# A change to a kernel

A Trainium2 kernel in raw Bass. Each change is traced through the code before it is run; then its result is given, and at the end why.

## The inputs

From the reference program:

~~~python
D_MODEL = 1024
BATCH = 1
SEQ = 256
DEPTH = 2
HEAD_DIM = 64
MLA_HEADS = 8
MLA_Q_RANK = 256
MLA_KV_RANK = 128
MLA_NOPE = 64
MLA_ROPE = 32
MLA_V = 64
DSA_HEADS = 4
IDX_HEADS = 8
IDX_DIM = 32
DSA_TOPK_MAX = 256
DIL_CONFIGS = ((128, 1), (512, 4), (2048, 16))
DIL_HEADS = 4
MIX_WIDTH = (MLA_HEADS + DSA_HEADS + DIL_HEADS) * HEAD_DIM
ROPE_THETA = 500000.0
ROT_HEAD_DIMS = HEAD_DIM // 4
ROT_IDX_DIMS = IDX_DIM // 4
Q_BLOCK = 128
N_GROUPS = 4
EXPERTS_PER_GROUP = 8
TOP_K_IN_GROUP = 2
EXPERT_HIDDEN = 256
DEEPNORM_ALPHA = (2.0 * DEPTH) ** 0.25
DEEPNORM_BETA = (8.0 * DEPTH) ** -0.25
LN_EPS = 1e-5
RMS_EPS = 1e-6
NEG_INF = -1e30
IN_SPLITS = (MLA_Q_RANK, MLA_KV_RANK, MLA_ROPE,
             DSA_HEADS * HEAD_DIM, HEAD_DIM, HEAD_DIM,
             IDX_HEADS * IDX_DIM, IDX_DIM, IDX_HEADS,
             3 * len(DIL_CONFIGS) * DIL_HEADS * HEAD_DIM)
IN_COLS = sum(IN_SPLITS)
GRID_W = 64
CTX_LEN = 256
N_MIXERS = 3
D_FF = 4 * D_MODEL
GLA_HEADS = 4
def setup_inputs(seed=0):
    out = dict(first_inputs(seed))
    for name, value in second_inputs(seed + 1).items():
        if name != "x":
            out[name + "_2"] = value
    return out
def setup_inputs(seed=0):
    import zlib
    import numpy as np
    out = dict(_drawn_inputs(seed))
    spreads = {}
    factors = {'mla_q_norm': 8.0,
     'mla_kv_norm': 8.0,
     'router_group_b': 8.0,
     'router_expert_b': 7.84,
     'gla_b_a2_2': 5.053,
     'gla_norm_2': 23.309,
     'ssd_conv_b_2': 8.0,
     'ssd_d_2': 8.0,
     'ssd_norm_2': 27.277}
    for name, (base, spread) in spreads.items():
        noise = np.random.default_rng([zlib.crc32(name.encode()), seed]).standard_normal(out[name].shape)
        drawn = base * np.exp(spread * noise) if base else spread * noise
        out[name] = __import__('jax').numpy.asarray(drawn.astype(out[name].dtype))
    for name, factor in factors.items():
        out[name] = (out[name] * factor).astype(out[name].dtype)
    return out
~~~

## The kernel

This version passes the check below. Parts that the changes do not touch are left out, as marked.

~~~python
import math
from contextlib import ExitStack
import numpy as np
import concourse.bass as bass
from concourse import mybir
F32 = mybir.dt.float32
F32R = mybir.dt.float32r
I32 = mybir.dt.int32
ALU = mybir.AluOpType
ACT = mybir.ActivationFunctionType
AX = mybir.AxisListType.X
P = 128
D = 1024
KT = D // P
SEQ = 256
# ... lines 16 to 18 left out
LN_EPS, RMS_EPS = 1e-5, 1e-6
# ... lines 20 to 27 left out
CHUNK = 512
# ... lines 29 to 76 left out
def bc(ap, axis, n):
    v = ap.unsqueeze(axis)
    shape = list(v.shape)
    shape[axis] = n
    return v.broadcast_to(shape)
class Ring:
    def __init__(self, full, empty):
        self.full, self.empty = full, empty
        self.uses = [0] * 8
        self.at = {}
    def plan(self, key, bank):
        self.at[key] = (bank, self.uses[bank])
        self.uses[bank] += 1
    def bank(self, key):
        return self.at[key][0]
    def claim(self, eng, key, l=0, step=0):
        b, i = self.at[key]
        eng.wait_ge(self.empty[b], l * self.uses[b] + (i + 1) + step)
    def filled(self, eng, key, l=0, step=0):
        b, i = self.at[key]
        eng.wait_ge(self.full[b], l * self.uses[b] + (i + 2) + step)
    def read(self, eng, key, l=0, step=0):
        b, i = self.at[key]
        eng.wait_ge(self.empty[b], l * self.uses[b] + (i + 2) + step)
    def fill_done(self, ins, key):
        ins.then_inc(self.full[self.at[key][0]], 1)
    def read_done(self, ins, key):
        ins.then_inc(self.empty[self.at[key][0]], 1)
def plan_block1(full, empty):
    r = Ring(full, empty)
    keys = [("xT", t, h) for t in range(TT) for h in range(2)]
# ... lines 108 to 153 left out
def block1(nc, io, c, X, dram_ada):
    with ExitStack() as ctx:
        place = [ctx]
        def sb(name, shape, dt=F32):
            return place[0].enter_context(nc.sbuf_tensor(name, shape, dt))
        def sem(name):
            return ctx.enter_context(nc.semaphore(name))
        ident, tab = c["ident"], c["tab"]
        bank = c["banks"]
# ... lines 163 to 169 left out
        ST = sb("ST", [P, 64])
# ... lines 171 to 173 left out
        BN = sb("BN", [P, TT, 2, 6])
        MV = sb("MV", [P, TT, 2])
        LN = sb("LN", [P, 2, D])
        RC = sb("RC", [P, MC_COLS])
# ... lines 178 to 189 left out
        DMASK = sb("DMASK", [P, 3 * P])
# ... lines 191 to 224 left out
        empty = [sem(f"a_empty{b}") for b in range(8)]
# ... lines 226 to 228 left out
        landed = [sem(f"a_{k}_weights_landed") for k in pieces]
# ... lines 230 to 233 left out
        ln_in = sem("a_ln_params")
# ... lines 235 to 244 left out
        sq_in, sq_out = sem("a_var"), sem("a_std")
# ... lines 246 to 388 left out
            def turn(l, key, blocks, step=P):
                r.claim(pe, key, l)
                pe.nop(nofuse=True)
                for j, src in enumerate(blocks):
                    m = src.shape[1]
                    last = nc.tensor.transpose(bank[r.bank(key)][0:m, j * P:(j + 1) * P], src, ident[:])
                r.fill_done(last, key)
# ... lines 396 to 684 left out
            def copy(l, key, dst, src, func=ACT.Copy):
                r.filled(act, key, l)
                r.read_done(nc.scalar.activation(dst, src, func), key)
# ... lines 688 to 795 left out
                def turned(q):
                    key = ("hT", q)
                    copy(l, key, H[q // MQ][:], bank[r.bank(key)][:, 0:2 * P].rearrange("p (f n) -> p f n", f=2))
# ... lines 799 to 1151 left out
def setup(nc, io, c, X):
    ident, snake, ramp, tab = c["ident"], c["snake"], c["ramp"], c["tab"]
    with ExitStack() as ctx:
        def sb(name, shape, dt=F32):
            return ctx.enter_context(nc.sbuf_tensor(name, shape, dt))
# ... lines 1157 to 1212 left out
def constants(nc, ctx):
    def sb(name, shape):
        return ctx.enter_context(nc.sbuf_tensor(name, shape, F32))
    c = {"ident": sb("ident", [P, P]), "snake": sb("snake_perm", [P, P]), "ramp": sb("ramp", [P, 8]),
         "tab": sb("tab", [P, 2, TT, NFREQ]), "cond": sb("cond", [P, KT, 32]), "acols": sb("acols", [P, DEPTH, 4, KT, 2])}
    c["banks"] = [ctx.enter_context(nc.psum_tensor(f"bank{b}", [P, 512], F32)) for b in range(8)]
    return c
SLOTS = 2
NEGCLAMP = 43.0
GH, GK, GV, GR = 4, 128, 256, 16
# ... lines 1223 to 1227 left out
SDI, SH, SG_, SR_, SN = 2048, 32, 8, 4, 128
SCONV = 5
S_X, S_B, S_C, S_DT = 2048, 4096, 5120, 6144
# ... lines 1231 to 1234 left out
        self.src, self.width, self.last = src, width, last
NB = 8
# ... lines 1237 to 1242 stand in the diff
        if b + 1 < NB:
            out += [("f1", b + 1, j) for j in range(4)]
        out += [("f2", b, n, kp) for n in range(2) for kp in range(2)]
    return out
def plan_block2(full, empty):
    r = Ring(full, empty)
# ... lines 1249 to 1254 stand in the diff
        for kind, b, *rest in mlp_steps():
            if kind == "f1":
# ... lines 1257 to 1264 left out
    def along(what, n, ts):
        return [(what, n, t) for t in ts]
# ... lines 1267 to 1272 left out
    keys += along("gv", 0, range(4)) + head_pre(0) + along("gv", 1, range(4)) + head_states(0) + head_pre(1)
# ... lines 1274 to 1284 stand in the diff
            conv += [("cum",), ("cd",)]
# ... lines 1286 to 1297 left out
    for g in range(SG_):
# ... lines 1299 to 1303 left out
        if g >= 1:
# ... lines 1305 to 1311 stand in the diff
    return r
def plan_chunks(io):
    def cols(name, c0, c1, r0=0, lead=0):
        w = io[name][lead]
        return w[r0:r0 + D, c0:c1].rearrange("(k p) n -> p k n", p=P)
    out = {}
    def add(key, src, last):
        out[key] = Stage(src, src.shape[2], last)
    def ffn(i):
        nt = 4 if i == 0 else 2
        for q, (kind, b, *rest) in enumerate(mlp_steps()):
            if q % 4 == 0:
                split = 64 * i + q + 4
                if kind == "f1":
                    add(("f1", i, b), cols("ffn_w1_2", b * CHUNK, (b + 1) * CHUNK, lead=i), split)
                else:
                    add(("f2", i, b), io["ffn_w2_2"][i, b * CHUNK:(b + 1) * CHUNK, :].rearrange("(k p) n -> p k n", p=P), split)
# ... lines 1329 to 1331 left out
    for what, c0 in (("gv", 2 * GDK), ("gg", 2 * GDK + GDV)):
        for n in range(2):
            add((what, n), cols("gla_w_in_2", c0 + n * CHUNK, c0 + (n + 1) * CHUNK), (what, n, 3))
# ... lines 1335 to 1341 stand in the diff
        add(("sz", n), cols("ssd_w_in_2", n * CHUNK, (n + 1) * CHUNK), ("sz", 2 * n + 1))
# ... lines 1343 to 1347 left out
def block2_constants():
# ... lines 1349 to 1351 left out
    first = np.ones(512, np.float32)
# ... lines 1353 to 1357 left out
def block2(nc, io, c, XA, dram_cum, dram_ada):
    with ExitStack() as ctx:
        def sb(name, shape, dt=F32):
            return ctx.enter_context(nc.sbuf_tensor(name, shape, dt))
        def sem(name):
            return ctx.enter_context(nc.semaphore(name))
        ident, snake, bank = c["ident"], c["snake"], c["banks"]
        with ExitStack() as low:
            XLO = low.enter_context(nc.sbuf_tensor("XLO", [P, KT, 2 * SEQ], F32R))
            WLO = low.enter_context(nc.sbuf_tensor("WLO", [P, SLOTS, KT, CHUNK], F32R))
        UT = sb("UT", [P, KT, 2 * SEQ])
        W = sb("W", [P, SLOTS, KT, CHUNK])
        MB = sb("MB", [P, 2, 2, D])
        LNP = sb("LNP", [P, 2, D])
# ... lines 1372 to 1377 stand in the diff
        ST = sb("ST2", [P, 96])
        BN = sb("BN2", [P, 4, 2, 6])
        MV = sb("MV2", [P, 4, 2])
        ARENA = 26624
# ... lines 1382 to 1389 stand in the diff
            HF = ml("MHF", [P, 512], F32)
            TMPF = ml("TMPF", [P, 2, 512], F32)
        with ExitStack() as conv:
            for name, n in (("ahead_of_XHI", 14336), ("XHI", 4096), ("ahead_of_PHI", 5120), ("PHI", 3072)):
                part = conv.enter_context(nc.sbuf_tensor(name, [P, n], F32R))
                if name == "XHI":
                    XHI = part[:].rearrange("p (k n) -> p k n", k=KT)
            PHI = part[:].rearrange("p (b k n) -> p b k n", b=3, k=KT)
        A_ = sb("ARENA", [P, ARENA])
# ... lines 1399 to 1406 left out
        V = carve(4096).rearrange("p (t n) -> p t n", t=4)
        G = carve(4096).rearrange("p (t n) -> p t n", t=4)
# ... lines 1409 to 1414 left out
        S = carve(512).rearrange("p (z n) -> p z n", z=2)
# ... lines 1416 to 1434 left out
        SEGD = carve(2048).rearrange("p (j z h n) -> p j z h n", j=2, z=2, h=4)
# ... lines 1436 to 1441 stand in the diff
        ACC = A_[:, o + 1040:o + 2064].rearrange("p (b s n) -> p b s n", b=2, s=2)
# ... lines 1443 to 1449 stand in the diff
        WST = sb("WST", [P, 2, 64])
        EC = sb("EC", [P, 2, 64])
        NCUM = sb("NCUM", [P, 2, 64])
        DROW = sb("DROW", [P, 3, 64])
        full = [sem(f"b_full{b}") for b in range(8)]
        empty = [sem(f"b_empty{b}") for b in range(8)]
# ... lines 1456 to 1458 left out
        number = {k: n for n, k in enumerate(order)}
        landed = [sem(f"b_weights_landed{s}") for s in range(SLOTS)]
        part_done = sem("b_partial_chunk_used")
        partial = [k for k in order if chunks[k].last is None]
        hi_done, lo_done = sem("b_pieces_high"), sem("b_pieces_low")
        sum_used = sem("b_sum_pieces_used")
        ul_done = sem("b_x_low_part")
        conv_hi, conv_lo = sem("b_conv_weights_high"), sem("b_conv_weights_low")
        x_low = sem("b_mixer_x_low")
# ... lines 1468 to 1471 left out
        ln_in = sem("b_ln_params")
        conv_in = sem("b_conv_rows")
# ... lines 1474 to 1478 left out
        cbc_in = [sem(f"b_cum_spread{s}") for s in range(2)]
# ... lines 1480 to 1485 stand in the diff
        w2_zero = sem("b_gate_weights_cleared")
# ... lines 1487 to 1492 left out
        pads = sem("b_conv_pads")
# ... lines 1494 to 1502 left out
        STEPS_F = mlp_steps()
        def rows_view(slot):
            return W[:, slot].rearrange("p k n -> p (k n)").rearrange("p (k n) -> p k n", k=4)
        def piece_src(i, q):
            kind, b, *rest = STEPS_F[q]
            slot = number[(kind, i, b)] % SLOTS
            if kind == "f1":
                return W[:, slot, :, rest[0] * P:(rest[0] + 1) * P]
            return rows_view(slot)[:, 2 * rest[1]:2 * rest[1] + 2, rest[0] * CHUNK:(rest[0] + 1) * CHUNK]
        def piece_view(ring, q):
            k = 8 if STEPS_F[q][0] == "f1" else 2
            return ring[q % PIECES][:].rearrange("p (k n) -> p k n", k=k)
# ... lines 1515 to 1527 left out
        def _(sp):
# ... lines 1529 to 1531 left out
            for n, key in enumerate(order):
                if n >= SLOTS:
# ... lines 1534 to 1536 left out
                    elif isinstance(chunks[old].last, int):
                        sp.wait_ge(lo_done, chunks[old].last)
                    else:
                        r.filled(sp, chunks[old].last)
                for half in range(2):
                    if key[0] == "f2":
                        dst = rows_view(n % SLOTS)[:, 2 * half:2 * half + 2, :]
                        src = chunks[key].src[:, 2 * half:2 * half + 2, :]
                    else:
                        dst = W[:, n % SLOTS, 4 * half:4 * half + 4, 0:chunks[key].width]
                        src = chunks[key].src[:, 4 * half:4 * half + 4, :]
                    sp.dma_start(dst, src).then_inc(landed[n % SLOTS], 16)
        @block.gpsimd
        def _(pool):
            pool.wait_ge(start, 1)
            pool.dma_start(GB2[:], io["gla_b_a2_2"][0].rearrange("z (h p) -> p (z h)", p=P), allow_slow_non_contiguous=True).then_inc(rows_in, 16)
            pool.dma_start(TRI, io["tri"]).then_inc(w2_in, 16)
            pool.dma_start(RST, io["restart"].partition_broadcast(P)).then_inc(w2_in, 16)
            pool.dma_start(XA[:, 2:4, :], io["ctx_2"][0].rearrange("(t p) n -> p t n", p=P)).then_inc(w2_in, 16)
            pool.dma_start(NEGM[:], io["neg"]).then_inc(w2_in, 16)
# ... lines 1557 to 1568 stand in the diff
            ln_load(0, 0)
            gains_load(0)
            pool.wait_ge(w2_zero, 1)
# ... lines 1572 to 1579 stand in the diff
            pool.dma_start(DROW[:, 0, :], io["ssd_dt_bias_2"].rearrange("a z h -> a (z h)")[0, :].partition_broadcast(P)).then_inc(ssd_in, 16)
# ... lines 1581 to 1589 stand in the diff
            pool.wait_ge(xd_rdy, NX + 2 * SG_)
# ... lines 1591 to 1599 left out
        def _(pe):
            pe.wait_ge(start, 1)
            def weights(key):
                n = number[key]
                pe.wait_ge(landed[n % SLOTS], 32 * (n // SLOTS + 1))
                return W[:, n % SLOTS]
            def mm(key, cols, lhs, rhs, start=True, stop=True, rows=P):
                return nc.tensor.matmul(bank[r.bank(key)][0:rows, cols[0]:cols[1]], lhs, rhs, start=start, stop=stop)
            def turn(key, j, src):
                m = src.shape[1]
                k = src.shape[0]
                return nc.tensor.transpose(bank[r.bank(key)][0:m, j * P:j * P + k], src, ident[0:k, 0:k])
            def turned(tag, src, nt, snaked, ready=None):
                for k in range(KT):
                    key = ("uT", tag, k)
                    r.claim(pe, key)
                    if ready is not None:
                        ready(k)
                    for t in range(nt):
                        if snaked and t < 2:
                            last = mm(key, (t * P, (t + 1) * P), src(t, k), snake[:])
                        else:
                            last = turn(key, t, src(t, k))
# ... lines 1623 to 1628 stand in the diff
                for k in range(KT):
                    r.read(pe, ("uT", tag, k))
# ... lines 1631 to 1635 left out
            def along(key, w, t, width):
                r.claim(pe, key)
# ... lines 1638 to 1647 stand in the diff
                    if kind == "f1":
# ... lines 1649 to 1654 stand in the diff
                        continue
                    n, kp = rest
# ... lines 1657 to 1660 left out
                    for t in range(nt):
                        key = ("f2", i, b if nt == 4 else NB - 1, n, t)
                        first = kp == 0 and (nt == 4 or b == 0)
# ... lines 1664 to 1677 left out
            await_turned("m0")
# ... lines 1679 to 1768 left out
            turned("o0", out_tile, 4, True, lambda k: pe.wait_ge(o_rdy, 1 if k < KT // 2 else 2))
            await_turned("o0")
            for n in range(2):
# ... lines 1772 to 1790 stand in the diff
                key = ("cum",)
                r.claim(pe, key)
# ... lines 1793 to 1804 left out
                r.claim(pe, key)
                for z in range(2):
# ... lines 1807 to 1813 stand in the diff
                if m < NX + 2 * SG_:
# ... lines 1815 to 1909 left out
            r.claim(pe, key)
# ... lines 1911 to 1917 stand in the diff
            def copy(key, dst, src, func=ACT.Copy, **kw):
                r.filled(act, key)
                r.read_done(nc.scalar.activation(dst, src, func, **kw), key)
            def turned(tag, nt, lay, kind):
                for k in range(KT):
                    key = ("uT", tag, k)
                    b = bank[r.bank(key)]
                    r.filled(act, key)
                    if kind is None:
                        last = nc.scalar.activation(UT[:, k, 0:nt * P], b[:, 0:nt * P], ACT.Copy)
                    else:
                        for s in range(nt // 2):
# ... lines 1930 to 1947 stand in the diff
                    if q >= PIECES:
                        piece_used(act, i, q - PIECES)
                    nc.scalar.activation(piece_view(WPH, q), piece_src(i, q), ACT.Copy).then_inc(hi_done, 1)
            def std(n, a, b):
                act.wait_ge(sq_in, n)
                nc.scalar.activation(ST[:, 16 + a:16 + b], ST[:, a:b], ACT.Sqrt).then_inc(sq_out, 1)
# ... lines 1954 to 1960 left out
            for h in range(GH):
                nc.scalar.activation(LSG[:, h, :], LSG[:, h, :], ACT.Ln, bias=1.0).then_inc(lsg_out, 1)
# ... lines 1963 to 1999 left out
            std(1, 0, 8)
# ... lines 2001 to 2022 stand in the diff
                act.drain()
                nc.scalar.activation(DA[:], DA[:], ACT.Ln, bias=1.0)
                nc.scalar.activation(DROW[:, 1, :], DROW[:, 1, :], ACT.Exp).then_inc(sp_out, 1)
# ... lines 2026 to 2034 left out
            for m in range(NX + 2 * SG_ + 1):
# ... lines 2036 to 2043 left out
                if m >= 1:
# ... lines 2045 to 2050 left out
                    if q < NX:
                        nc.scalar.activation(XD[:, q % 2, :].rearrange("p (s n) -> p s n", s=2), acc, ACT.Silu, bias=bias).then_inc(xd_rdy, 1)
                    elif q < NX + SG_:
                        nc.scalar.activation(BDL[:, q - NX, :], acc[:, 0, :], ACT.Silu, bias=bias)
                        nc.scalar.activation(XD[:, q % 2, SEQ:2 * SEQ], acc[:, 1, :], ACT.Silu, bias=bias).then_inc(xd_rdy, 1)
                    else:
                        nc.scalar.activation(CDL[:, q - NX - SG_, :], acc[:, 0, :], ACT.Silu, bias=bias).then_inc(xd_rdy, 1)
# ... lines 2058 to 2097 left out
            def turned_out(g):
# ... lines 2099 to 2101 left out
                for q in range(2):
                    k = 2 * g + q
                    last = nc.scalar.activation(XTOK[:, 2 + q, g * SEQ:(g + 1) * SEQ], b[:, q * SEQ:(q + 1) * SEQ], ACT.Copy,
                                                scale=NGC[:, k:k + 1])
# ... lines 2106 to 2111 left out
            for g in range(SG_):
                if g + 1 < SG_:
                    segments(g + 1)
                    state_copy(g + 1)
                    gate(g + 1)
# ... lines 2117 to 2131 stand in the diff
                    for t in range(nt):
                        key = (name, *args, n, t)
                        tmp = TMPR[:, (n * nt + t) % 2, :]
                        r.filled(v, key)
                        if scale is None:
                            last = nc.vector.tensor_tensor(tmp, bank[r.bank(key)][:, :], MB[:, a, t // 2, sl], ALU.mult)
                        else:
                            last = nc.vector.scalar_tensor_tensor(tmp, bank[r.bank(key)][:, :], scale(t), MB[:, a, t // 2, sl], ALU.mult, ALU.mult)
# ... lines 2140 to 2155 stand in the diff
                v.wait_ge(sq_out, nsq)
                nc.vector.reciprocal(ST[:, 32:32 + nt], ST[:, 16:16 + nt])
# ... lines 2158 to 2173 stand in the diff
                    v.drain()
                    hf, hh = HF[:, 0:nt * P], HH[b % 2][:, j, 0:nt * P]
# ... lines 2176 to 2185 left out
                def sums(b, n):
                    if nt == 2 and b < NB - 1:
                        return
                    sl = slice(n * CHUNK, (n + 1) * CHUNK)
                    for t in range(nt):
                        key = ("f2", i, b, n, t)
                        r.filled(v, key)
                        r.read_done(nc.vector.tensor_tensor(TMPF[:, t % 2, :], bank[r.bank(key)][:, :], MB[:, 1, t // 2, sl], ALU.mult), key)
# ... lines 2194 to 2204 stand in the diff
                        sums(b, rest[0])
            nc.vector.memset(WA2, 0.0).then_inc(w2_zero, 1)
            nc.vector.tensor_scalar(acols[:, :, 1::2], acols[:, :, 1::2], 1.0, None, ALU.add).then_inc(cols_rdy, 1)
# ... lines 2208 to 2317 left out
            def variance(n):
                v.drain()
                nc.vector.tensor_scalar(ST[:, 8 * n:8 * n + 8], ST[:, 8 * n:8 * n + 8], RMS_EPS, None, ALU.add).then_inc(sq_in, 1)
            def normed(n):
                v.wait_ge(sq_out, n + 1)
# ... lines 2323 to 2356 left out
            squares(2)
# ... lines 2358 to 2385 stand in the diff
                v.wait_ge(sp_out, 1)
# ... lines 2387 to 2400 left out
                v.drain()
# ... lines 2402 to 2408 stand in the diff
                    cum_parts()
# ... lines 2410 to 2488 left out
            nc.vector.tensor_tensor(UT[:, :, 0:SEQ], XLO[:, :, 0:SEQ].bitcast(F32), XHI[:, :, 0:SEQ].bitcast(F32), ALU.add).then_inc(x_whole, 1)
# ... lines 2490 to 2501 left out
            nc.vector.tensor_reduce(ST[:, 2:4], RMS[:], AX, ALU.add).then_inc(rms_rdy, 1)
# ... lines 2503 to 2515 stand in the diff
_SECOND = ["c_2", "ctx_2", "c_ctx_2", "ada_w_2", "ada_b_2", "ln_g_2", "ln_b_2", "ffn_w1_2", "ffn_w2_2",
# ... lines 2517 to 2519 left out
def hybrid_kernel(nc, io, out):
    with ExitStack() as ctx:
        c = constants(nc, ctx)
        XA = ctx.enter_context(nc.sbuf_tensor("XA", [P, 4, D], F32))
# ... lines 2524 to 2543 left out
    arrays, io = {}, {}
# ... lines 2545 to 2547 left out
        io[name] = nc.dram_tensor(f"in_{name}", a.shape, _mybir.dt.from_np(a.dtype), kind="ExternalInput").ap()
# ... lines 2549 to 2552 left out
~~~

## The check

Each version is built for the chip and then run in the instruction-level simulator with its race detector on. The run must end, and the outputs must be finite and agree with the reference within bounds. A version can fail by a data race, a semaphore race, a deadlock, NaN or inf, wrong values, a read of memory that it has not written, or a refusal by the build. The simulator fills memory that was never written with NaN and refuses most reads of bytes that still belong to an earlier tile. The race detector takes semaphore waits and drains, with what follows from them, as order. Queue order serves between TensorE's matmuls and transposes, except in the row-tile case below; on another engine it does not order a compute instruction's write after an earlier compute instruction's read, whatever the distance. It also counts as data races, when nothing orders them, two engines on one PSUM bank and 32-partition quadrant, reads included; two matmuls from different row tiles of one tiling mode into one bank and quadrant; and two Pool instructions in which different Q7 cores both read or both write the same 16 partitions, the cores being counted from each operand's start partition. A wait on an engine's compute instruction covers its earlier compute instructions. Most reads of SBUF or PSUM bytes last written under another tensor's name are refused, padding included.

## Change 1, to the kernel above

~~~diff
--- before.py
+++ after.py
@@ -1237,6 +1237,9 @@
 PIECES = 4
 CUM_AT = 8
 TINY = 1e-37
+X_LN = (4, 8, 10, 12)
+SQ_LN = (3, 7, 10, 12)
+SQ_RMS = 9
 def mlp_steps():
     out = [("f1", 0, j) for j in range(4)]
     for b in range(NB):
@@ -1249,6 +1252,8 @@
     keys = []
     def turned(tag):
         return [("uT", tag, k) for k in range(KT)]
+    def split(tag, nt):
+        return [("uT", tag, s, j) for s in range(nt // 2) for j in range(4)]
     def plan_ffn(i):
         nt = 4 if i == 0 else 2
         sums = 0
@@ -1274,11 +1279,14 @@
     keys += along("gg", 0, range(2)) + head_out(0) + head_states(1) + along("gg", 0, range(2, 4)) + head_out(1)
     keys += along("gg", 1, range(2)) + head_pre(2) + head_pre(3) + head_states(2) + head_states(3)
     keys += along("gg", 1, range(2, 4)) + head_out(2) + head_out(3)
-    keys += turned("o0") + [("gy", n, t) for n in range(2) for t in range(4)] + turned("f0")
+    keys += turned("o0") + [("gy", n, t) for n in range(2) for t in range(4)] + split("f0", 4)
     for n, k in enumerate(keys):
         r.plan(k, n % 8)
     plan_ffn(0)
-    keys = [("cw",)] + turned("m1") + [("dt", t) for t in range(4)]
+    r.plan(("cw",), 0)
+    for (s, j), b in zip(((s, j) for s in range(2) for j in range(4)), (0, 1, 6, 7, 2, 3, 4, 5)):
+        r.plan(("uT", "m1", s, j), b)
+    keys = [("dt",), ("dtT",)]
     conv = []
     for m in range(NX + 2 * SG_ + 1):
         if m == CUM_AT:
@@ -1305,7 +1313,7 @@
             r.plan(("yT", g - 1), 2)
     r.plan(("yT", SG_ - 1), 2)
     r.plan(("rms",), 4)
-    keys = [("sy", n, t) for n in range(2) for t in range(2)] + turned("f1")
+    keys = [("sy", n, t) for n in range(2) for t in range(2)] + split("f1", 2)
     for n, k in enumerate(keys):
         r.plan(k, n % 8)
     plan_ffn(1)
@@ -1335,7 +1343,7 @@
     for n in range(2):
         add(("gy", n), cols("gla_w_out_2", n * CHUNK, (n + 1) * CHUNK), ("gy", n, 3))
     ffn(0)
-    add("dt", cols("ssd_w_in_2", S_DT, S_DT + 2 * SH), ("dt", 3))
+    add(("dt",), cols("ssd_w_in_2", S_DT, S_DT + 2 * SH), ("dt",))
     for n in range(8):
         add(("sc", n), cols("ssd_w_in_2", S_X + n * CHUNK, S_X + (n + 1) * CHUNK), ("sc", 4 * n + 3))
     for n in range(4):
@@ -1372,6 +1380,8 @@
         NEGM = sb("NEGM", [P, 2, P])
         YI = sb("YI", [P, 2, 256])
         NGC = sb("NGC", [P, 2 * KT])
+        GCOL = sb("GCOL", [P, 3, 2, KT])
+        FOLD = sb("FOLD", [P, KT, 2])
         RMS = sb("RMS", [P, 2, SG_])
         acols = c["acols"]
         GB2 = sb("GB2", [P, 8])
@@ -1382,8 +1392,9 @@
         with ExitStack() as mlp:
             def ml(name, shape, dt=F32R):
                 return mlp.enter_context(nc.sbuf_tensor(name, shape, dt))
-            UH, UL = ml("UH", [P, KT, 2 * SEQ]), ml("UL", [P, KT, 2 * SEQ])
+            UH = ml("UH", [P, KT, 2 * SEQ])
             WPH = [ml(f"WPH{q}", [P, 1024]) for q in range(PIECES)]
+            UL = ml("UL", [P, KT, 2 * SEQ])
             WPL = [ml(f"WPL{q}", [P, 1024]) for q in range(PIECES)]
             HH = [ml(f"MHH{q}", [P, 4, 512]) for q in range(2)]
             HL = [ml(f"MHL{q}", [P, 4, 512]) for q in range(2)]
@@ -1436,6 +1447,7 @@
         SSB = carve(512)
         Z = carve(1024).rearrange("p (b t n) -> p b t n", b=2, t=2)
         CDS = A_[0:32, 21760:22272].rearrange("p (z n) -> p z n", z=2)
+        DTL = A_[0:2 * SH, 21760:22272]
         XW = MB[:, :, 1, :].rearrange("p b (t n) -> p b t n", t=2)
         o = 18432
         PRE = A_[:, o:o + 1040].rearrange("p (b s n) -> p b s n", b=2, s=2)
@@ -1443,7 +1455,7 @@
         XD = A_[:, o + 2064:o + 3088].rearrange("p (b n) -> p b n", b=2)
         CW = A_[:, o + 3088:o + 3280].rearrange("p (m k) -> p m k", k=6)
         SUMS = A_[:, o + 4096:o + 5120].rearrange("p (z j n) -> p z j n", z=2, j=2)
-        CVR = A_[0:6, 12288:16384]
+        CVR = A_[0:6, 8192:12288]
         DT = sb("DT", [P, 4, 64])
         DA = sb("DA", [P, 4, 64])
         CUM = sb("CUM", [P, 5, 64])
@@ -1480,6 +1492,10 @@
         sums_in = sem("b_sum_matrices")
         mb_in = sem("b_ada_gains")
         cols_rdy = sem("b_ada_cols")
+        gcol_in, folded = sem("b_ln_columns"), sem("b_ada_cols_folded")
+        gained = sem("b_ln_gain_applied")
+        high_done = sem("b_x_high_part")
+        dt_hi, dt_lo = sem("b_dt_weights_high"), sem("b_dt_weights_low")
         x_rdy = sem("b_x_ready")
         sq_in, sq_out = sem("b_var"), sem("b_std")
         lsg_in, lsg_out, lsg_used = sem("b_gate_exponent"), sem("b_gate_log"), sem("b_gate_log_used")
@@ -1557,12 +1573,12 @@
             def ln_load(i, j):
                 n = 2 * i + j
                 if n:
-                    pool.wait_ge(x_rdy, n)
+                    pool.wait_ge(gained, n)
                 pool.dma_start(LNP[:, 0, :], io["ln_g_2"][i, j, :].partition_broadcast(P)).then_inc(ln_in, 16)
                 pool.dma_start(LNP[:, 1, :], io["ln_b_2"][i, j, :].partition_broadcast(P)).then_inc(ln_in, 16)
             def gains_load(i):
                 if i:
-                    pool.wait_ge(x_rdy, 2)
+                    pool.wait_ge(x_rdy, X_LN[1])
                 for a in range(2):
                     for s in range(2 if i == 0 else 1):
                         pool.dma_start(MB[:, a, s, :], dram_ada[i, s, (2 + 3 * a) * D:(3 + 3 * a) * D].partition_broadcast(P)).then_inc(mb_in, 16)
@@ -1572,8 +1588,12 @@
             for z in range(2):
                 pool.dma_start(WA2[z * GR:(z + 1) * GR, z, :], io["gla_w_a2_2"][0, z]).then_inc(gn_in, 16)
             pool.dma_start(GGAIN, io["gla_norm_2"][0, :].partition_broadcast(P)).then_inc(gain_in, 16)
+            for n in range(3):
+                for q, name in enumerate(("ln_g_2", "ln_b_2")):
+                    pool.dma_start(GCOL[:, n, q, :], io[name][n // 2, n % 2].rearrange("(k p) -> p k", p=P),
+                                   allow_slow_non_contiguous=True).then_inc(gcol_in, 16)
             ln_load(0, 1)
-            r.read(pool, ("f2", 0, NB - 1, 1, 3))
+            r.filled(pool, ("f1", 0, 4 * NB - 1))
             for k in range(SCONV):
                 pool.dma_start(CVR[k:k + 1, :], io["ssd_conv_w_2"][0, k:k + 1, :]).then_inc(conv_in, 16)
             pool.dma_start(CVR[5:6, :], io["ssd_conv_b_2"][0:1, :]).then_inc(conv_in, 16)
@@ -1581,9 +1601,9 @@
             pool.dma_start(DROW[:, 1, :], io["ssd_a_log_2"].rearrange("a z h -> a (z h)")[0, :].partition_broadcast(P)).then_inc(ssd_in, 16)
             pool.dma_start(DROW[:, 2, 0:SH], io["ssd_d_2"][0, :].partition_broadcast(P)).then_inc(ssd_in, 16)
             pool.dma_start(NGC[:], io["ssd_norm_2"][0].rearrange("(k p) -> p k", p=P), allow_slow_non_contiguous=True).then_inc(ng_in, 16)
-            ln_load(1, 0)
             gains_load(1)
             pool.dma_start(SUMS, io["sums"]).then_inc(sums_in, 16)
+            ln_load(1, 0)
             r.read(pool, ("cd",))
             pool.dma_start(dram_cum.rearrange("z h n -> h z n"), CDS[:]).then_inc(cum_st, 16)
             pool.wait_ge(cum_st, 16)
@@ -1623,6 +1643,20 @@
                     r.fill_done(last, key)
             def x_tile(t, k):
                 return XA[:, t, k * P:(k + 1) * P]
+            def turned_x(tag, nt, snaked, before):
+                for s in range(nt // 2):
+                    pe.wait_ge(x_rdy, before + 2 * s + 2)
+                    for j in range(4):
+                        key = ("uT", tag, s, j)
+                        r.claim(pe, key)
+                        for k in (2 * j, 2 * j + 1):
+                            for t in (2 * s, 2 * s + 1):
+                                c = 2 * (k % 2) + t % 2
+                                if snaked and t < 2:
+                                    last = mm(key, (c * P, (c + 1) * P), x_tile(t, k), snake[:])
+                                else:
+                                    last = turn(key, c, x_tile(t, k))
+                        r.fill_done(last, key)
             def out_tile(t, k):
                 return OT[:, k // 2, t, (k % 2) * P:(k % 2 + 1) * P]
             def await_turned(tag):
@@ -1638,10 +1672,8 @@
                 for k in range(KT):
                     last = mm(key, (0, width), UT[:, k, t * P:(t + 1) * P], w[:, k, 0:width], k == 0, k == KT - 1)
                 r.fill_done(last, key)
-            def ffn(i, nt, nth):
-                pe.wait_ge(x_rdy, nth)
-                turned(f"f{i}", x_tile, nt, False)
-                pe.wait_ge(ul_done, KT * (i + 1))
+            def ffn(i, nt, before):
+                turned_x(f"f{i}", nt, False, before)
                 for q, (kind, b, *rest) in enumerate(STEPS_F):
                     pe.wait_ge(lo_done, 64 * i + q + 1)
                     wh, wl = piece_view(WPH, q), piece_view(WPL, q)
@@ -1649,6 +1681,8 @@
                         key = ("f1", i, 4 * b + rest[0])
                         r.claim(pe, key)
                         for k in range(KT):
+                            if q == 0 and k % 2 == 0:
+                                pe.wait_ge(ul_done, 8 * i + (4 if nt == 4 else 0) + k // 2 + 1)
                             for z, (a, x) in enumerate(((wh, UH), (wh, UL), (wl, UH))):
                                 last = mm(key, (0, nt * P), a[:, k, :], x[:, k, 0:nt * P], k == 0 and z == 0, k == KT - 1 and z == 2)
                         r.fill_done(last, key)
@@ -1772,19 +1806,30 @@
                 w = weights(("gy", n))
                 for t in range(4):
                     along(("gy", n, t), w, t, CHUNK)
-            ffn(0, 4, 1)
-            pe.wait_ge(x_rdy, 2)
+            ffn(0, 4, 0)
             pe.wait_ge(conv_in, 96)
             key = ("cw",)
             r.claim(pe, key)
             for m in range(NX + 2 * SG_):
                 last = nc.tensor.transpose(bank[r.bank(key)][:, 6 * m:6 * m + 6], CVR[:, m * P:(m + 1) * P], ident[0:6, 0:6])
             r.fill_done(last, key)
-            turned("m1", x_tile, 4, True)
-            await_turned("m1")
-            w = weights("dt")
+            turned_x("m1", 4, True, X_LN[0])
+            n = number[("dt",)] % SLOTS
+            key = ("dt",)
+            pe.wait_ge(dt_lo, 1)
+            r.claim(pe, key)
+            for k in range(KT):
+                if k % 2 == 0:
+                    pe.wait_ge(x_low, 4 + k // 2 + 1)
+                for z, (a, x) in enumerate(((PHI[:, 2], XHI), (PHI[:, 2], XLO), (WLO[:, n], XHI))):
+                    last = mm(key, (0, 512), a[:, k, 0:2 * SH], x[:, k, :], k == 0 and z == 0, k == KT - 1 and z == 2, rows=2 * SH)
+            r.fill_done(last, key)
+            key = ("dtT",)
+            r.read(pe, ("dt",))
+            r.claim(pe, key)
             for t in range(4):
-                along(("dt", t), w, t, 64)
+                last = turn(key, t, DTL[:, t * P:(t + 1) * P])
+            r.fill_done(last, key)
             def sums():
                 pe.wait_ge(da_rdy, 1)
                 pe.wait_ge(sums_in, 16)
@@ -1807,7 +1852,6 @@
                     for jt in range(2):
                         last = mm(key, (z * SEQ, (z + 1) * SEQ), DA[:, jt, z * 32:z * 32 + 32], SUMS[:, z, jt, :], jt == 0, jt == 1, rows=32)
                 r.fill_done(last, key)
-            pe.wait_ge(x_low, KT)
             for m in range(NX + 2 * SG_ + 1):
                 if m == CUM_AT:
                     sums()
@@ -1911,7 +1955,7 @@
             r.fill_done(mm(key, (0, 2), snake[:], ST[:, 2:4]), key)
             out_part(1, 0)
             out_part(1, 1)
-            ffn(1, 2, 3)
+            ffn(1, 2, X_LN[1])
         @block.scalar
         def _(act):
             act.wait_ge(start, 1)
@@ -1930,18 +1974,16 @@
                             last = nc.scalar.activation(UT[:, k, s * SEQ:(s + 1) * SEQ], b[:, s * SEQ:(s + 1) * SEQ], ACT.Identity,
                                                         bias=acols[:, lay, kind, k, s:s + 1], scale=acols[:, lay, kind + 1, k, s:s + 1])
                     r.read_done(last, key)
-            def turned_split(tag, nt, lay, kind, high):
-                for k in range(KT):
-                    key = ("uT", tag, k)
-                    b = bank[r.bank(key)]
+            def split(tag, s, lay, kind, high):
+                for j in range(4):
+                    key = ("uT", tag, s, j)
                     r.filled(act, key)
-                    for dst in (UT, high):
-                        for s in range(nt // 2):
-                            last = nc.scalar.activation(dst[:, k, s * SEQ:(s + 1) * SEQ], b[:, s * SEQ:(s + 1) * SEQ], ACT.Identity,
-                                                        bias=acols[:, lay, kind, k, s:s + 1], scale=acols[:, lay, kind + 1, k, s:s + 1])
-                    r.read_done(last, key)
-            def high_parts(i):
-                for q, (kind, b, *rest) in enumerate(STEPS_F):
+                    for k in (2 * j, 2 * j + 1):
+                        last = nc.scalar.activation(high[:, k, s * SEQ:(s + 1) * SEQ], bank[r.bank(key)][:, (k % 2) * SEQ:(k % 2 + 1) * SEQ],
+                                                    ACT.Identity, bias=acols[:, lay, kind, k, s:s + 1], scale=acols[:, lay, kind + 1, k, s:s + 1])
+                    last.then_inc(high_done, 1)
+            def high_parts(i, q0, q1):
+                for q, (kind, b, *rest) in tuple(enumerate(STEPS_F))[q0:q1]:
                     if q % 4 == 0:
                         n = number[(kind, i, b)]
                         act.wait_ge(landed[n % SLOTS], 32 * (n // SLOTS + 1))
@@ -2001,22 +2043,32 @@
             part("gg", 1, range(2, 4))
             std(2, 8, 16)
             turned("o0", 4, 0, None)
-            std(3, 0, 4)
-            turned_split("f0", 4, 0, 2, UH)
-            high_parts(0)
-            std(4, 0, 4)
-            act.wait_ge(pads, 1)
+            high_parts(0, 0, PIECES)
+            act.wait_ge(folded, 1)
+            for s in range(2):
+                for t in (2 * s, 2 * s + 1):
+                    std(SQ_LN[0] + t, t, t + 1)
+                split("f0", s, 0, 2, UH)
+            high_parts(0, PIECES, len(STEPS_F))
             copy(("cw",), CW, bank[r.bank(("cw",))][:, 0:192].rearrange("p (m k) -> p m k", k=6))
-            turned_split("m1", 4, 1, 0, XHI)
+            std(SQ_LN[1], 0, 2)
+            split("m1", 0, 1, 0, XHI)
+            std(SQ_LN[1] + 1, 2, 4)
+            n = number[("dt",)]
+            act.wait_ge(landed[n % SLOTS], 32 * (n // SLOTS + 1))
+            nc.scalar.activation(PHI[:, 2, :, 0:2 * SH], W[:, n % SLOTS, :, 0:2 * SH], ACT.Copy).then_inc(dt_hi, 1)
+            split("m1", 1, 1, 0, XHI)
             def conv_high(m):
                 n = number[("sc", m // 4)]
                 if m % 4 == 0:
                     act.wait_ge(landed[n % SLOTS], 32 * (n // SLOTS + 1))
-                if m >= 3:
-                    r.filled(act, ("sc", m - 3))
+                if m >= 2:
+                    r.filled(act, ("sc", m - 3) if m >= 3 else ("dt",))
                 nc.scalar.activation(PHI[:, m % 3], W[:, n % SLOTS, :, (m % 4) * P:(m % 4 + 1) * P], ACT.Copy).then_inc(conv_hi, 1)
             conv_high(0)
             conv_high(1)
+            copy(("dt",), DTL, bank[r.bank(("dt",))][0:2 * SH, :])
+            act.wait_ge(pads, 1)
             def dt_logs():
                 act.wait_ge(sp_in, 1)
                 nc.scalar.activation(DA[:], DA[:], ACT.Exp)
@@ -2117,15 +2169,50 @@
                 if g >= 1:
                     turned_out(g - 1)
             turned_out(SG_ - 1)
-            std(5, 0, 2)
-            std(6, 0, 2)
-            turned_split("f1", 2, 1, 2, UH)
-            high_parts(1)
-            std(7, 0, 2)
+            std(SQ_RMS, 0, 2)
+            high_parts(1, 0, PIECES)
+            for t in range(2):
+                std(SQ_LN[2] + t, t, t + 1)
+            split("f1", 0, 1, 2, UH)
+            high_parts(1, PIECES, len(STEPS_F))
+            std(SQ_LN[3], 0, 2)
         @block.vector
         def _(v):
             v.wait_ge(start, 1)
-            def residual(name, args, nt, a, scale=None):
+            def stats(t, n):
+                v.drain()
+                nc.vector.bn_stats(BN[:, t, n, :], XA[:, t, n * CHUNK:(n + 1) * CHUNK])
+            def variances(t0, t1):
+                v.drain()
+                for t in range(t0, t1):
+                    nc.vector.bn_aggr(MV[:, t, :], BN[:, t, :, :].rearrange("p a b -> p (a b)"))
+                v.drain()
+                nc.vector.tensor_scalar(ST[:, t0:t1], MV[:, t0:t1, 1], LN_EPS, None, ALU.add).then_inc(sq_in, 1)
+            def normalize(nsq, t0, t1):
+                variances(t0, t1)
+                v.wait_ge(sq_out, nsq)
+                nc.vector.reciprocal(ST[:, 32 + t0:32 + t1], ST[:, 16 + t0:16 + t1])
+                v.drain()
+                for t in range(t0, t1):
+                    nc.vector.tensor_scalar(XA[:, t, :], XA[:, t, :], MV[:, t, 0:1], ST[:, 32 + t:33 + t],
+                                            ALU.subtract, ALU.mult).then_inc(x_rdy, 1)
+            def apply_gain(nth, t):
+                v.wait_ge(ln_in, 32 * nth)
+                nc.vector.tensor_tensor(XA[:, t, :], XA[:, t, :], LNP[:, 0, :], ALU.mult)
+                v.drain()
+                return nc.vector.tensor_tensor(XA[:, t, :], XA[:, t, :], LNP[:, 1, :], ALU.add)
+            def lows(tag, s, lay, kind, high, low, done, first):
+                sl = slice(s * SEQ, (s + 1) * SEQ)
+                for j in range(4):
+                    key = ("uT", tag, s, j)
+                    v.wait_ge(high_done, first + 4 * s + j + 1)
+                    for k in (2 * j, 2 * j + 1):
+                        nc.vector.tensor_scalar(UT[:, k, sl], bank[r.bank(key)][:, (k % 2) * SEQ:(k % 2 + 1) * SEQ],
+                                                acols[:, lay, kind + 1, k, s:s + 1], acols[:, lay, kind, k, s:s + 1], ALU.mult, ALU.add)
+                    v.drain().then_inc(r.empty[r.bank(key)], 1)
+                    nc.vector.tensor_tensor(low[:, 2 * j:2 * j + 2, sl], UT[:, 2 * j:2 * j + 2, sl], high[:, 2 * j:2 * j + 2, sl].bitcast(F32),
+                                            ALU.subtract).then_inc(done, 1)
+            def residual(name, args, nt, a, nsq, scale=None, between=None):
                 v.wait_ge(mb_in, 64 if name == "gy" else 96)
                 for n in range(2):
                     sl = slice(n * CHUNK, (n + 1) * CHUNK)
@@ -2140,16 +2227,13 @@
                         r.read_done(last, key)
                         v.drain()
                         nc.vector.scalar_tensor_tensor(XA[:, t, sl], XA[:, t, sl], ALPHA, tmp, ALU.mult, ALU.add)
-            def layer_norm(nth, nsq, nt):
-                v.drain()
-                for t in range(nt):
-                    for j in range(2):
-                        nc.vector.bn_stats(BN[:, t, j, :], XA[:, t, j * 512:(j + 1) * 512])
-                v.drain()
-                for t in range(nt):
-                    nc.vector.bn_aggr(MV[:, t, :], BN[:, t, :, :].rearrange("p a b -> p (a b)"))
-                v.drain()
-                nc.vector.tensor_scalar(ST[:, 0:nt], MV[:, 0:nt, 1], LN_EPS, None, ALU.add).then_inc(sq_in, 1)
+                        stats(t, n)
+                        if n == 1:
+                            normalize(nsq + t, t, t + 1)
+                        if between is not None:
+                            between(n, t)
+            def last_norm(nth, nsq, nt):
+                variances(0, nt)
                 v.wait_ge(ln_in, 32 * nth)
                 for t in range(nt):
                     nc.vector.scalar_tensor_tensor(XA[:, t, :], XA[:, t, :], MV[:, t, 0:1], LNP[:, 0, :], ALU.subtract, ALU.mult)
@@ -2158,16 +2242,11 @@
                 v.drain()
                 for t in range(nt):
                     nc.vector.scalar_tensor_tensor(XA[:, t, :], XA[:, t, :], ST[:, 32 + t:33 + t], LNP[:, 1, :], ALU.mult, ALU.add)
-                v.drain().then_inc(x_rdy, 1)
+            def low_part(i, q):
+                v.wait_ge(hi_done, 64 * i + q + 1)
+                nc.vector.tensor_tensor(piece_view(WPL, q), piece_src(i, q), piece_view(WPH, q).bitcast(F32),
+                                        ALU.subtract).then_inc(lo_done, 1)
             def ffn(i, nt):
-                for k in range(KT):
-                    r.read(v, ("uT", f"f{i}", k))
-                    nc.vector.tensor_tensor(UL[:, k, 0:nt * P], UT[:, k, 0:nt * P], UH[:, k, 0:nt * P].bitcast(F32),
-                                            ALU.subtract).then_inc(ul_done, 1)
-                def low_part(q):
-                    v.wait_ge(hi_done, 64 * i + q + 1)
-                    nc.vector.tensor_tensor(piece_view(WPL, q), piece_src(i, q), piece_view(WPH, q).bitcast(F32),
-                                            ALU.subtract).then_inc(lo_done, 1)
                 def hidden(b, j):
                     key = ("f1", i, 4 * b + j)
                     src = bank[r.bank(key)][:, 0:nt * P]
@@ -2194,11 +2273,17 @@
                         v.drain()
                         nc.vector.scalar_tensor_tensor(XA[:, t, sl], XA[:, t, sl], ALPHA if nt == 2 or b == 0 else 1.0, TMPF[:, t % 2, :],
                                                        ALU.mult, ALU.add)
-                for q in range(2):
-                    low_part(q)
+                        if b == NB - 1:
+                            stats(t, n)
+                            if n == 1 and t % 2 == 1 and i == 0:
+                                normalize(SQ_LN[1] + t // 2, t - 1, t + 1)
                 for q, (kind, b, *rest) in enumerate(STEPS_F):
                     if q + 2 < len(STEPS_F):
-                        low_part(q + 2)
+                        low_part(i, q + 2)
+                    if 2 <= q < 2 + nt:
+                        last = apply_gain(2 * i + 1, q - 2)
+                        if q == 1 + nt:
+                            last.then_inc(gained, 1)
                     if kind == "f1":
                         hidden(b, rest[0])
                     elif rest[1] == 1:
@@ -2358,28 +2443,42 @@
             squares(3)
             variance(1)
             normed(1)
-            residual("gy", (), 4, 0)
-            layer_norm(1, 3, 4)
+            v.wait_ge(gcol_in, 96)
+            for lay, kind, n in ((0, 2, 0), (1, 0, 1), (1, 2, 2)):
+                shift, scale = acols[:, lay, kind], acols[:, lay, kind + 1]
+                nc.vector.tensor_tensor(FOLD[:], scale, bc(GCOL[:, n, 1, :], 2, 2), ALU.mult)
+                v.drain()
+                nc.vector.tensor_tensor(shift, shift, FOLD[:], ALU.add)
+                nc.vector.tensor_tensor(scale, scale, bc(GCOL[:, n, 0, :], 2, 2), ALU.mult)
+                v.drain()
+            v.drain().then_inc(folded, 1)
+            def gy_between(n, t):
+                if n == 0 and t == 3:
+                    for q in range(2):
+                        low_part(0, q)
+                if n == 1 and t % 2 == 1:
+                    lows("f0", t // 2, 0, 2, UH, UL, ul_done, 0)
+            residual("gy", (), 4, 0, SQ_LN[0], None, gy_between)
             ffn(0, 4)
-            layer_norm(2, 4, 4)
+            lows("m1", 0, 1, 0, XHI, XLO, x_low, 8)
+            n = number[("dt",)] % SLOTS
+            v.wait_ge(dt_hi, 1)
+            nc.vector.tensor_tensor(WLO[:, n, :, 0:2 * SH], W[:, n, :, 0:2 * SH], PHI[:, 2, :, 0:2 * SH].bitcast(F32),
+                                    ALU.subtract).then_inc(dt_lo, 1)
+            lows("m1", 1, 1, 0, XHI, XLO, x_low, 8)
             for b in range(2):
                 nc.vector.memset(PRE[:, b], 0.0)
             v.drain().then_inc(pads, 1)
-            r.read(v, ("cw",))
-            r.filled(v, ("dt", 3))
-            for k in range(KT):
-                r.read(v, ("uT", "m1", k))
-                nc.vector.tensor_tensor(XLO[:, k], UT[:, k], XHI[:, k].bitcast(F32), ALU.subtract).then_inc(x_low, 1)
             def conv_low(m):
                 w = (slice(None), number[("sc", m // 4)] % SLOTS, slice(None), slice((m % 4) * P, (m % 4 + 1) * P))
                 v.wait_ge(conv_hi, m + 1)
                 nc.vector.tensor_tensor(WLO[w], W[w], PHI[:, m % 3].bitcast(F32), ALU.subtract).then_inc(conv_lo, 1)
             def dt_logits():
                 v.wait_ge(ssd_in, 48)
-                for t in range(4):
-                    key = ("dt", t)
-                    r.filled(v, key)
-                    r.read_done(nc.vector.tensor_tensor(DT[:, t, :], bank[r.bank(key)][:, 0:64], DROW[:, 0, :], ALU.add), key)
+                key = ("dtT",)
+                r.filled(v, key)
+                r.read_done(nc.vector.tensor_tensor(DT[:], bank[r.bank(key)][:, :].rearrange("p (t n) -> p t n", t=4)[:, :, 0:2 * SH],
+                                                    bc(DROW[:, 0, :], 1, 4), ALU.add), key)
                 v.drain()
                 nc.vector.scalar_tensor_tensor(DA[:], DT[:], -1.0, DT[:], ALU.mult, ALU.min).then_inc(sp_in, 1)
             def dt_steps():
@@ -2402,7 +2501,12 @@
             conv_low(0)
             conv_low(1)
             dt_logits()
+            r.read(v, ("cw",))
             for m in range(NX + 2 * SG_):
+                if m in (16, 17):
+                    last = apply_gain(2, m - 16)
+                    if m == 17:
+                        last.then_inc(gained, 1)
                 if m == 3:
                     dt_steps()
                 if m == CUM_AT + 3:
@@ -2503,13 +2607,18 @@
             r.filled(v, ("rms",))
             r.read_done(nc.vector.tensor_scalar(ST[:, 0:2], bank[r.bank(("rms",))][:, 0:2], RMS_EPS, None, ALU.add), ("rms",))
             v.drain().then_inc(sq_in, 1)
-            v.wait_ge(sq_out, 5)
-            nc.vector.reciprocal(ST[:, 16:18], ST[:, 16:18])
+            v.wait_ge(sq_out, SQ_RMS)
+            nc.vector.reciprocal(ST[:, 36:38], ST[:, 16:18])
             v.drain()
-            residual("sy", (), 2, 0, lambda t: ST[:, 16 + t:17 + t])
-            layer_norm(3, 6, 2)
+            def sy_between(n, t):
+                if n == 1 and t == 0:
+                    for q in range(2):
+                        low_part(1, q)
+                if n == 1 and t == 1:
+                    lows("f1", 0, 1, 2, UH, UL, ul_done, 16)
+            residual("sy", (), 2, 0, SQ_LN[2], lambda t: ST[:, 36 + t:37 + t], sy_between)
             ffn(1, 2)
-            layer_norm(4, 7, 2)
+            last_norm(4, SQ_LN[3], 2)
 _FIRST = ["x", "positions", "w_in", "mla_q_norm", "mla_kv_norm", "mla_w_uq", "mla_w_ukv", "w_o", "ln1_g", "ln1_b",
           "router_group_w", "router_group_b", "router_expert_w", "router_expert_b", "expert_w_gate",
           "expert_w_up", "expert_w_down", "ln2_g", "ln2_b"]
~~~

### Trace

1. Hunks in order.
- Constants X_LN, SQ_LN, SQ_RMS are added.
- The plan gets `split` keys. m1 takes banks 0,1,6,7 then 2,3,4,5, and dt shrinks to `("dt",)` and `("dtT",)`.
- The dt chunk key becomes a tuple whose last use is `("dt",)`.
- GCOL and FOLD are added. UL and WPH swap places, DTL is added, and CVR moves to words 8192..12288.
- Six semaphores are added.
- Pool: `gained` guards LNP, gcol loads are added, conv rows load earlier, and `ln_load(1,0)` comes after SUMS.
- PE: `turned_x`, split-precision dt with a transpose, and per-k waits in ffn.
- Act: `split`, `high_parts` in two ranges, per-tile `std`.
- Vector: stats, normalize, apply_gain, lows, the column folding, and a new last norm.

2. sq_in and sq_out. RMS uses 1 and 2. gy calls `normalize(nsq + t, ...)` with 3,4,5,6, and act runs `std(SQ_LN[0] + t, t, t + 1)` with 3..6. ffn(0) uses 7 + t//2: t=1 gives 7, t=3 gives 8. Act has 7 on columns 0:2 and 8 on 2:4. SQ_RMS is 9, sy is 10 and 11, last is 12. All match in order and columns.

3. x_rdy. One increment per tile: gy makes 4, ffn(0) 8, sy 10. PE waits `before + 2 * s + 2`: f0 2,4; m1 6,8; f1 10. `gains_load(1)` waits 8, after every ffn(0) read of MB. The last norm no longer increments it. The output store's wait is not among the printed lines and is not guessed at.

4. high_done, ul_done, x_low. Splits make 8, 16, 20; `lows` starts at 0, 8, 16. PE waits ul_done 5..8 for i=0 and 9..12 for i=1. At k=0, i=0, value 5 means all of s=0 and j=0 of s=1. At k=7, value 8. x_low uses 5..8 likewise, which also replaces the removed wait for KT.

5. Does the bank get two readers at once? Act reads it and its last activation increments high_done. Vector waits for that, reads, then `v.drain().then_inc(r.empty[...], 1)` frees it. Act has moved to another bank. There is one empty increment per use, as the Ring counts.

6. Does `lows` overwrite UT while gy matmuls read it? After (n=1,t=1) vector writes columns 0:256. PE's remaining gy(1,2) and gy(1,3) read columns 256:512. Vector has waited `filled` for t=0,1. s=1 follows gy(1,3). The token halves separate the accesses.

7. XA. f0 transposes read normalized tiles, and `apply_gain` writes them at q=2..5. By then vector has passed high_done 8, which act raised after PE's fills. The first sums come at q=9, so ALPHA multiplies the gained x. Conv m=16,17 gains tiles 0,1 after m1's last fill, and f1 gains at q=2,3. Each mult and add has a drain between, and drains in `lows` follow the normalization.

8. LNP. `apply_gain` waits 32, 64, 96 and the last norm 128; loads wait gained 1, 2, 3. Pool stops at `ln_load(1,0)` until m=17. Does vector need pool sooner? PE's sums at m=8 needs SUMS, now issued before that load. The cum store comes after; the printed part of the conv loop asks nothing of it.

9. Folding. `bc(GCOL[:, n, 1, :], 2, 2)` is [128,8,2], like acols and FOLD. shift += (1+scale)*b comes before scale *= g, with drains. Pairs (0,2),(1,0),(1,2) take norms 0,1,2, the norms feeding f0, m1, f1. Six gcol DMAs make 96. Act waits `folded` before f0.

10. Arena words: UH 0..4096, WPH to 8192, UL to 12288, WPL to 16384, HH to 20480, HL to 24576, HF to 25088, TMPF to 26112. CVR lies on UL; `r.filled(pool, ("f1", 0, 4 * NB - 1))` follows the last read of UL. XHI at 14336 covers WPL and HH, but `split` waits for m1 fills, which lie behind all f2 matmuls on PE. PHI[:,2] at 25600 covers part of TMPF; act writes it after `std(SQ_LN[1] + 1, 2, 4)`, raised after the last TMPF read and drain. SUMS waits x_rdy 8 through `gains_load(1)`.

11. Early WPH and WPL. For layer 0 act has seen the last o0 fill, behind both o_rdy steps and all OT reads. For layer 1 act writes 4096..8192 after SQ_RMS while sy may run. XTOK tiles 2,3 hold sy's operands, written by `turned_out`. Do they lie there? XTOK's and TMPR's carves are left out, so the overlap cannot be shown. This stays the largest open risk.

12. Cycle at the end of ffn(0)? Vector at t=1 waits sq_out 7; act first copies cw; PE needs conv_in 96 and bank 0. Pool needs gained 1 and the last f1 fill, both earlier. If bank 0 held f2(7,1,2), this would lock. The f2 bank lines are left out. Of the m1 s=0 banks, any still held by f2(1,2) or (1,3) would be freed before vector waits for 8, so only bank 0 matters. No printed line puts such a key there.

13. Startup of f1 weights. `low_part(0, q)` at gy (0,3) needs chunk f1 0, whose slot is freed by gy(0,3)'s fill: PE only. For layer 1, act's `high_parts(1, 0, PIECES)` precedes std 10. The slot comes from an earlier sy chunk, and the four sy groups go to four distinct banks, so PE need not await normalization.

14. dt path. UT/XLO and W/WLO are allocated over the same bytes. `lows` writes UT, reads it as UT, then writes XLO, which PE reads. Act reads W then dt_hi; vector writes WLO then dt_lo; PE reads WLO. `conv_high(2)` waits filled dt before reusing PHI[:,2]. The output is 64 rows by 512. DTL is [64,512], written by act; PE waits `r.read(pe, ("dt",))`. Each turn is [64,128] to [128,64] at t*128. Vector reads [128,4,64] with one PSUM input. Legal. CDS shares DTL's bytes but is filled after the cd matmuls, behind dtT on PE.

15. gains and pads. PRE is memset after m1 fills; act waits pads before the conv loop. `r.read(v, ("cw",))` precedes the loop that uses CW. FOLD and GCOL add 256 bytes; the full total cannot be formed.

16. RMS scale now sits at ST 36:38, so per-tile std writes to 16,17 and reciprocals at 32,33 do not destroy it before sy t=1.

17. Weighing. No printed line yields a certain fault; the counts agree and the fresh aliases are ordered. The riskiest access is the early `high_parts(1, 0, PIECES)` into 4096..8192, with `std(SQ_RMS, 0, 2)` before it closing the reads up to the rms, though not sy's operands if they were placed there. A race there or a lock at cw would be the likely ways to be wrong. The forecast is a pass.

Verdict before the run: it passes the check (chance of passing: 76 in 100).

### Result

The version passed the check. It also gave the right result on a Trainium2 chip.

## Why change 1 passed

A near version failed with a data race:

~~~text
RaceCondition: Single-core race (core 0)
WRITE(ARENA) without proper synchronization with prior op WRITE(XHI) which is Activation instruction #577, but this WRITE is only synchronized with Activation instructions through #576. The current op is SDMA packets on SWDGE queue 0 (qPoolDynamic) engines 0,1,2,3,4,5,6,7,8,9,10,11,12,13,14,15 (#80 on engine 0).
Prior Instruction I-11973 : ACT Activation wait:S[b_full0]>=31 out=[dt.float32r@XHI_set:[[4096, 128], [1, 256]]] in=[dt.float32@bank0_set:[[512, 128], [1, 256]], dt.float32@acols_set+64:[[128, 128], [1, 1]], dt.float32@acols_set+80:[[128, 128], [1, 1]], 0] func=ActivationFunctionType.Identity 
[cut]
~~~

From that version to this one (the hunks that bear on the fault; 5 others are left out):

~~~diff
--- before.py
+++ after.py
@@ -1455,5 +1456,5 @@
         CW = A_[:, o + 3088:o + 3280].rearrange("p (m k) -> p m k", k=6)
         SUMS = A_[:, o + 4096:o + 5120].rearrange("p (z j n) -> p z j n", z=2, j=2)
-        CVR = A_[0:6, 12288:16384]
+        CVR = A_[0:6, 8192:12288]
         DT = sb("DT", [P, 4, 64])
         DA = sb("DA", [P, 4, 64])
@@ -1593,5 +1594,5 @@
                                    allow_slow_non_contiguous=True).then_inc(gcol_in, 16)
             ln_load(0, 1)
-            r.read(pool, ("f2", 0, NB - 1, 1, 3))
+            r.filled(pool, ("f1", 0, 4 * NB - 1))
             for k in range(SCONV):
                 pool.dma_start(CVR[k:k + 1, :], io["ssd_conv_w_2"][0, k:k + 1, :]).then_inc(conv_in, 16)
@@ -1807,4 +1808,10 @@
                     along(("gy", n, t), w, t, CHUNK)
             ffn(0, 4, 0)
+            pe.wait_ge(conv_in, 96)
+            key = ("cw",)
+            r.claim(pe, key)
+            for m in range(NX + 2 * SG_):
+                last = nc.tensor.transpose(bank[r.bank(key)][:, 6 * m:6 * m + 6], CVR[:, m * P:(m + 1) * P], ident[0:6, 0:6])
+            r.fill_done(last, key)
             turned_x("m1", 4, True, X_LN[0])
             n = number[("dt",)] % SLOTS
@@ -1817,10 +1824,4 @@
                 for z, (a, x) in enumerate(((PHI[:, 2], XHI), (PHI[:, 2], XLO), (WLO[:, n], XHI))):
                     last = mm(key, (0, 512), a[:, k, 0:2 * SH], x[:, k, :], k == 0 and z == 0, k == KT - 1 and z == 2, rows=2 * SH)
-            r.fill_done(last, key)
-            pe.wait_ge(conv_in, 96)
-            key = ("cw",)
-            r.claim(pe, key)
-            for m in range(NX + 2 * SG_):
-                last = nc.tensor.transpose(bank[r.bank(key)][:, 6 * m:6 * m + 6], CVR[:, m * P:(m + 1) * P], ident[0:6, 0:6])
             r.fill_done(last, key)
             key = ("dtT",)
~~~

One place that breaks is `CVR`, which the conv-row DMAs fill and whose words serve other buffers at other times.

The near version had `CVR = A_[0:6, 12288:16384]`. XHI starts at arena word 14336, so its k = 0 to 3 lie inside CVR. The message's Activation writes `XHI_set` at its start, with `acols_set+64` and `+80`: the k = 0, s = 0 write of `split("m1", 0, 1, 0, XHI)`. Pool waited only for the read of `("f2", 0, NB - 1, 1, 3)`. That split needs x_rdy 6, so it waits neither for that read nor for the DMAs. PE waited for `conv_in` only after the dt matmuls.

Two things now hold. `A_[0:6, 8192:12288]` is exactly UL and misses XHI. `r.filled(pool, ("f1", 0, 4 * NB - 1))` follows the last UL read, since key 31 is the last f1 group. Also, `pe.wait_ge(conv_in, 96)` and the cw transposes precede `turned_x("m1", ...)`, so the DMAs land before any XHI write.

The original kernel kept the old CVR words safe by that second order. The rule, from the check, is that overlapping writes need a semaphore or drain path, except between TensorE's matmuls and transposes, where queue order serves outside the row-tile case. The simulator and the chip run both passed; which of the two guards alone would suffice was not run.

The trace in hindsight. The forecast was right. Step 10 decided it: CVR on UL, guarded by the last f1 fill. It did not mention the second guard, the `conv_in` wait ahead of m1; step 12 touches that wait only as a possible lock. The recounts agree: sq_out 3 to 12, x_rdy 4, 8, 10, high_done 8, 16, 20, first sums at q = 9, and 256 added bytes. Step 11 (carves of XTOK and TMPR), step 12 (f2 banks, closed by "No printed line puts such a key there"), step 13 (the sy slot) and step 3 (the output store) rested on left-out lines. The pass settles for the checker that no race or lock arises there; the chip run gave the right result.

To carry over. When a DMA into a shared arena is started earlier or its consumer moved, list every buffer over its words and find, for each reader and writer on either side, the wait that orders it or the word ranges that keep it apart.
